# A change to a kernel

A Trainium2 kernel in Tile. Each change is traced through the code before it is run; then its result is given, and at the end why.

## The inputs

From the reference program:

~~~python
D_MODEL = 1024
BATCH = 1
SEQ = 512
DEPTH = 1
MIX_WIDTH = D_MODEL
SSM_WIDTH = MIX_WIDTH // 2
SSM_GROUP = 16
SSM_GROUPS = SSM_WIDTH // SSM_GROUP
SSM_STATE = 64
ATTN_WIDTH = MIX_WIDTH - SSM_WIDTH
HEAD_DIM = 64
N_Q_HEADS = ATTN_WIDTH // HEAD_DIM
N_KV_HEADS = 2
Q_PER_KV = N_Q_HEADS // N_KV_HEADS
KV_WIDTH = N_KV_HEADS * HEAD_DIM
IN_WIDTH = SSM_WIDTH + ATTN_WIDTH + 2 * KV_WIDTH
WINDOW = 128
BLOCK = 128
ROPE_DIM = HEAD_DIM // 4
ROPE_THETA = 500000.0
D_FF = -(-8 * D_MODEL // (3 * 256)) * 256
NORM_EPS = 1e-6
DT_MIN = 1e-3
DT_MAX = 1e-1
MASK_VALUE = -1e30
DEPTH_2 = 2
N_MIXERS = 2
N_ATTN_LAYERS = (DEPTH_2 + 1) // 2
N_HGRN_LAYERS = DEPTH_2 // 2
ATTN_HEAD_DIM = 64
ATTN_HEADS = D_MODEL // ATTN_HEAD_DIM
DILATED_PATTERNS = ((128, 1), (512, 4), (2048, 16))
N_GROUPS = len(DILATED_PATTERNS)
ROPE_THETA_2 = 10000.0
HGRN_EXPAND = 128
HGRN_HEADS = D_MODEL // HGRN_EXPAND
HGRN_DK = HGRN_EXPAND
HGRN_DV = D_MODEL // HGRN_HEADS
HGRN_CHUNK = 64
def setup_inputs(seed=0):
    out = dict(first_inputs(seed))
    for name, value in second_inputs(seed + 1).items():
        if name != "x":
            out[name + "_2"] = value
    return out
def setup_inputs(seed=0):
    import zlib
    import numpy as np
    out = dict(_drawn_inputs(seed))
    spreads = {}
    factors = {'ssm_lambda_re': 200.0,
     'b_glu': 5.164,
     'attn_sinks': 7.005,
     'hgrn_norm_g_2': 67.866,
     'lb_logits_2': 8.0,
     'ssm_lambda_im': 35.104,
     'ssm_log_dt': 40.856,
     'ssm_b_re': 48.376,
     'ssm_b_im': 48.768,
     'ssm_c_re': 48.768,
     'ssm_c_im': 48.928}
    for name, (base, spread) in spreads.items():
        noise = np.random.default_rng([zlib.crc32(name.encode()), seed]).standard_normal(out[name].shape)
        drawn = base * np.exp(spread * noise) if base else spread * noise
        out[name] = __import__('jax').numpy.asarray(drawn.astype(out[name].dtype))
    for name, factor in factors.items():
        out[name] = (out[name] * factor).astype(out[name].dtype)
    return out
~~~

## The kernel

This version passes the check below. Parts that the changes do not touch are left out, as marked.

~~~python
import math
from functools import partial
from contextlib import ExitStack
import numpy as np
import concourse.bass as bass
import concourse.tile as tile
from concourse import mybir
from concourse._compat import with_exitstack
import concourse._compat as _compat
def _warn_once_fixed(msg, *args, **kwargs):
    kwargs.pop("level", None)
_compat.warn_once_per_call_stack = _warn_once_fixed
# ... lines 13 to 20 left out
BF = mybir.dt.bfloat16
I32 = mybir.dt.int32
AF = mybir.ActivationFunctionType
OP = mybir.AluOpType
PSUM = bass.MemoryType.PSUM
S, D = 512, 1024
# ... lines 27 to 30 left out
def _two_pi():
    c1 = 6.28125
# ... lines 33 to 35 left out
def _ka(w, c0, n, k0=0, nk=8):
# ... lines 37 to 67 left out
def _attn_spec():
    def w(a):
        return a["attn_w_in_2"][0].reshape(D, 3, 3, 16, 64)
    def cat(parts, kh):
# ... lines 72 to 114 left out
class Stream:
    AHEAD, STAGE_AHEAD, SLOTS = 4, 2, 6
    def __init__(self, K, labels, dram):
        self.K, self.labels, self.dram = K, labels, dram
# ... lines 119 to 123 left out
            t = self.K.wst.tile([128, CE], F32, name="wst")
# ... lines 125 to 127 left out
    def _split(self):
        i = self.split
        K = self.K
        while self.loaded <= i + self.STAGE_AHEAD:
            self._load()
        if i < len(self.labels):
            t = self.st.pop(i)
            hi = K.wsp.tile([128, CE], FR, name="whi")
            lo = K.wsp.tile([128, CE], FR, name="wlo")
            K.nc.scalar.activation(hi, t, AF.Copy)
# ... lines 138 to 140 left out
    def prefetch(self, upto, oldest):
        while self.split <= min(upto, oldest + self.SLOTS - 1):
# ... lines 143 to 145 left out
    def take(self, *labels, ahead=AHEAD):
        i0, out = self.used, []
        for label in labels:
            i = self.used
            assert self.labels[i] == label, (self.labels[i], label)
            self.prefetch(i + ahead, i0)
            self.used += 1
# ... lines 153 to 160 stand in the diff
    for _ in range(n):
        if gen is not None and next(gen, _END) is _END:
            return None
    return gen
def proj_group0(K, h, add):
    return K.proj_group([("ao", k) for k in range(4)], [h(k) for k in range(4)], add, True, False, bank="mm", lag=2)
class Kern:
    def __init__(self, ctx, tc, ins, labels):
        self.tc, self.nc, self.ins = tc, tc.nc, ins
        e = ctx.enter_context
        self.const = e(tc.tile_pool(name="const", bufs=1))
        self.wst = e(tc.tile_pool(name="wst", bufs=3))
        self.wsp = e(tc.tile_pool(name="wsp", bufs=6))
        self.xp = e(tc.tile_pool(name="xp", bufs=1))
        self.sm = e(tc.tile_pool(name="sm", bufs=6))
        self.gp = e(tc.tile_pool(name="gp", bufs=2))
        self.dr = e(tc.tile_pool(name="dr", bufs=1, space=bass.MemoryType.DRAM))
        self.ps = e(tc.tile_pool(name="ps", bufs=1, space=PSUM))
        self.ws = Stream(self, labels, ins["wstream"])
        nc = self.nc
        self.ident = self.const.tile([128, 128], F32, name="ident")
        nc.gpsimd.dma_start(self.ident, ins["c_ident"])
# ... lines 183 to 186 left out
        self.after = ExitStack()
        self.x = None
        self.xT = None
# ... lines 190 to 197 left out
    def form_a(self, ps, w, t0, t1, xT, nk=8):
        for k in range(nk):
            self.mm3(ps, w[0][:, k, :], w[1][:, k, :], xT[0][:, k, t0:t1], xT[1][:, k, t0:t1], k == 0, k == nk - 1)
# ... lines 201 to 206 left out
    def bcast(self, name, n=D):
        t = self.gp.tile([128, n], F32, name="gb")
        a = self.ins[name]
        self.nc.scalar.dma_start(t, bass.AP(tensor=a.tensor, offset=a.offset, ap=[[0, 128], [1, n]]))
        return t
    def flush(self, n=None):
        while self.pend and (n is None or n > 0):
            self.pend.pop(0)()
            if n is not None:
                n -= 1
    def later(self, gen=None):
        if gen is not None:
            self.lag.append(gen)
# ... lines 220 to 248 left out
    def ln_tail(self, gname, bname, out=None, pool=None):
        K, nc = self, self.nc
# ... lines 251 to 253 left out
        xT = None if out is not None else self.new_xT(pool)
# ... lines 255 to 259 left out
        def norm(tb):
# ... lines 261 to 263 left out
            junk = K.xp.tile([128, D], BF, name="junk")
# ... lines 265 to 298 left out
    def ffn(self, groups, up_tiles, dn_label, hid, add, norm, last_ready=None):
        K = self
        H = {}
        xT = self.xT
# ... lines 303 to 360 left out
        K, nc = self, self.nc
# ... lines 362 to 386 left out
        self.xT = self.xT_next
    def proj_group(self, labels, hT, add, first, last, norm=None, when=0, bank="dn", lag=0):
        K = self
# ... lines 390 to 407 left out
    def attn(self, ctx):
        K, nc, tc = self, self.nc, self.tc
        mm = nc.tensor.matmul
        xT = self.xT
# ... lines 412 to 417 left out
        rot = const("rot", [128, 2, S])
# ... lines 419 to 453 left out
        def qk(hp, g):
# ... lines 455 to 458 left out
            for c in range(2):
# ... lines 460 to 466 left out
                if c:
# ... lines 468 to 470 left out
                    if g:
                        v = [x.rearrange("p c (t m) -> p c t m", t=4) for x in (a, t, s)]
                        tab = [rot[:, i].rearrange("p (m t) -> p t m", t=4)[:, None].to_broadcast([128, 2, 4, 128])
                               for i in range(2)]
                    else:
                        v, tab = [a, t, s], [rot[:, i:i + 1].to_broadcast([128, 2, S]) for i in range(2)]
# ... lines 477 to 490 left out
                v = pool.tile([128, 4, 256], F32, name="v0", bufs=2)
# ... lines 492 to 497 left out
            vn = K.gp.tile([128, 4, 256], F32, name="gb")
# ... lines 499 to 505 left out
        def att(hp):
# ... lines 507 to 518 left out
            A = slice(None)
# ... lines 520 to 564 left out
            c0 = pool.tile([128, 4, 2], F32, name="c0", bufs=2)
# ... lines 566 to 569 left out
            def scale(g, t):
# ... lines 571 to 591 left out
            def pv_(g, t):
                d = PT.pop((g, t))
                for u in range(2):
                    if (g, t, u) == (0, 0, 0):
                        continue
                    for h in range(2):
                        if g:
                            c = slice(2 * t + u, S, 4)
                            v = V12[hp][:, 2 * t + u, (g - 1) * 128 + 64 * h:(g - 1) * 128 + 64 * h + 64]
                        else:
                            c = slice(t * 128, t * 128 + 128)
# ... lines 603 to 607 left out
            scale(*units[0])
            scale(*units[1])
# ... lines 610 to 615 left out
            nc.vector.tensor_copy(c0, pb[:, 0:8].rearrange("p (b h) -> p b h", b=4))
            yield
            for n in range(len(units) + 1):
                if n < len(units):
                    tr(*units[n])
                if n + 2 < len(units):
                    scale(*units[n + 2])
# ... lines 623 to 625 left out
            if hT[0] is None:
                nc.scalar.activation(oT[:, hp, :], po, AF.Copy)
# ... lines 628 to 630 left out
        for hp in range(8):
            for n, _ in enumerate(proj(hp)):
                a = step(a, 1)
            while a is not None:
                a = step(a)
            a = att(hp)
        hT[0] = K.new_xT()
        for hp in range(7):
            if hp == 4:
                a = step(a)
            nc.scalar.activation(hT[0][0][:, hp, :], oT[:, hp, :], AF.Copy)
            nc.vector.tensor_sub(hT[0][1][:, hp, :], oT[:, hp, :], hT[0][0][:, hp, :].bitcast(F32))
        K.x = x = K.xp.tile([128, 4, D], F32, name="x")
# ... lines 644 to 646 left out
        def add(tb, half, ps, first, last):
            if last:
                fns[0](tb, half, ps, False, True, 1.0)
            else:
                xs = x[:, tb, half * 512:half * 512 + 512]
                nc.vector.scalar_tensor_tensor(xs, xs, ALPHA if first else 1.0, ps, op0=OP.mult, op1=OP.add)
        def h(k):
            return hT[0][0][:, k, :], hT[0][1][:, k, :]
        for n, _ in enumerate(proj_group0(K, h, add)):
            a = step(a, 2 if n > 2 else 1)
        while a is not None:
            a = step(a)
        inner.close()
        self.after = ExitStack()
        pr = self.after.enter_context(tc.tile_pool(name="xr0", bufs=1))
        fns.extend(K.ln_tail("ln_mix_g0", "ln_mix_b0", pool=pr))
        for _ in K.proj_group([("ao", k) for k in range(4, 8)], [h(k) for k in range(4, 8)], add, False, True, fns[1]):
            pass
        self.xT = self.xT_next
    def angles(self, pool, th, n, cos, sin):
        K, nc = self, self.nc
        k = pool.tile([128, n], F32, name="ang_k")
        nc.vector.tensor_scalar(k, th, 1.0 / (2 * math.pi), 12582912.0, op0=OP.mult, op1=OP.add)
        nc.vector.tensor_scalar(k, k, -12582912.0, None, op0=OP.add)
        for c in _TWO_PI:
            nc.vector.scalar_tensor_tensor(th, k, -c, th, op0=OP.mult, op1=OP.add)
        nc.vector.tensor_scalar(th, th, 3.1415925, -3.1415925, op0=OP.min, op1=OP.max)
        nc.vector.scalar_tensor_tensor(k, th, -1.0, th, op0=OP.mult, op1=OP.max)
        nc.vector.tensor_scalar(k, k, -1.0, math.pi / 2, op0=OP.mult, op1=OP.add)
        nc.scalar.activation(sin, th, AF.Sin)
        nc.scalar.activation(cos, k, AF.Sin)
    def mix(self, ctx):
        K, nc, tc = self, self.nc, self.tc
        mm = nc.tensor.matmul
        V, G, A = nc.vector, nc.gpsimd, nc.scalar
        c_ = ctx.enter_context(tc.tile_pool(name="mixc", bufs=1))
        long = ctx.enter_context(tc.tile_pool(name="mixl", bufs=1))
        qT = long.tile([128, 4, S], F32, name="qT")
        kT = long.tile([128, S], F32, name="kT")
        v = long.tile([128, 4, 128], F32, name="v")
        inner = ExitStack()
        pool = inner.enter_context(tc.tile_pool(name="s5", bufs=1))
        xin = pool.tile([128, 4, D], F32, name="X")
        def get_xin(tb):
            nc.sync.dma_start(xin[:, tb, :], K.ins["x"][tb * 128:(tb + 1) * 128, :])
        def load(name, shape, p=c_, dt=F32, q=nc.sync):
            t = p.tile(shape, dt, name="m_" + name)
            q.dma_start(t, K.ins[name])
            return t
        get_xin(0)
        g_pre = K.bcast("g_pre_mix")
        prm = load("s5_par", [128, 3, 16], q=A)
        pos_i = load("positions", [128, 4], dt=I32, q=G)
        inv = load("c_inv8", [128, 8], q=G)
        get_xin(1)
        K.ws._load()
        get_xin(2)
# ... lines 704 to 715 stand in the diff
        sink = load("sinks", [128, 8])
        bglu = load("b_glu", [128, 2, 4])
        gso = load("g_so", [128, 4])
        gao = load("g_ao", [128, 4])
        e16 = c_.tile([128, 16], F32, name="e16")
        V.memset(e16, math.e)
        ones = c_.tile([128, 2], F32, name="ones")
        V.memset(ones, 1.0)
        xT = K.new_xT()
        rr = {}
        def square(tb):
            ss = K.sm.tile([128, 1], F32, name="ss")
            junk = K.xp.tile([128, D], BF, name="junk")
            A.activation(junk, xin[:, tb, :], AF.Square, accum_out=ss)
            rr[tb] = K.rstd(ss, RMS_EPS, 1, 1.0 / D)
        def prenorm(tb):
            V.scalar_tensor_tensor(xin[:, tb, :], xin[:, tb, :], rr[tb][:, 0:1], g_pre, op0=OP.mult, op1=OP.mult)
# ... lines 733 to 738 left out
        dt = c_.tile([128, 16], F32, name="dt")
        G.tensor_tensor(dt, e16, prm[:, 2], op=OP.pow)
        th = c_.tile([128, 48], F32, name="th")
        cs = c_.tile([128, 2, 48], F32, name="cs")
        posf = c_.tile([128, 4], F32, name="posf")
        lr = c_.tile([128, 16], F32, name="lr")
        li = prm[:, 1]
        t16 = [c_.tile([128, 16], F32, name=f"t16_{i}") for i in range(4)]
        mag = c_.tile([128, 16], F32, name="mag")
        G.tensor_scalar(lr, prm[:, 0], -1e-4, 0.0, op0=OP.min, op1=OP.add)
        G.tensor_mul(t16[0], lr, dt)
        square(2)
        prenorm(2)
        K.transposes(xin[:, 1, :], xT, 1)
        square(3)
        V.tensor_copy(posf, pos_i)
        V.tensor_mul(th[:, 16:48].rearrange("p (t e) -> p t e", t=4), posf[:, :, None].to_broadcast([128, 4, 8]),
                     inv[:, None].to_broadcast([128, 4, 8]))
        V.tensor_mul(th[:, 0:16], li, dt)
        K.angles(c_, th, 48, cs[:, 0], cs[:, 1])
# ... lines 759 to 764 stand in the diff
        V.tensor_mul(den, lr, lr)
        V.tensor_mul(t16[2], li, li)
        V.tensor_add(den, den, t16[2])
        V.reciprocal(den, den)
        ar = c_.tile([128, 16], F32, name="ar")
        ai = c_.tile([128, 16], F32, name="ai")
        V.tensor_mul(ar, mag, c1)
        V.tensor_mul(ai, mag, s1_)
        am1 = t16[2]
        V.tensor_scalar(am1, ar, -1.0, None, op0=OP.add)
        fr = c_.tile([128, 16], F32, name="fr")
        fi = c_.tile([128, 16], F32, name="fi")
        V.tensor_mul(t16[0], am1, lr)
        V.tensor_mul(t16[3], ai, li)
        V.tensor_mul(fi, ai, lr)
        V.tensor_mul(fr, am1, li)
        V.tensor_add(t16[0], t16[0], t16[3])
        V.tensor_sub(t16[3], fi, fr)
        V.tensor_mul(fr, t16[0], den)
        V.tensor_mul(fi, t16[3], den)
        def cmul(e1, e2, outr, outi, xr, xi, yr, yi, t):
            e1.tensor_mul(t[0], xr, yr)
            e1.tensor_mul(t[1], xi, yi)
            e1.tensor_mul(t[2], xr, yi)
            e2.tensor_mul(t[3], xi, yr)
            e1.tensor_sub(outr, t[0], t[1])
            e2.tensor_add(outi, t[2], t[3])
        tb2 = K.xp.tile([128, 2, 16, 128], F32, name="x")
        tC, tS = tb2[:, 0], tb2[:, 1]
        e4 = [c_.tile([128, 16], F32, name=f"e4_{i}") for i in range(6)]
        ph = [[c_.tile([128, 16], F32, name=f"ph{n}_{i}") for i in range(2)] for n in range(2)]
        cmul(G, G, e4[0], e4[1], c1, s1_, c1, s1_, e4[2:])
        cmul(G, G, ph[0][0], ph[0][1], e4[0], e4[1], e4[0], e4[1], e4[2:])
        r4 = c_.tile([128, 16], F32, name="r4")
        G.tensor_mul(r4, mag, mag)
# ... lines 800 to 806 stand in the diff
                pr_, pi_ = ph[0]
                for o in range(0, n, 32):
                    w = min(n, 32)
                    bc = [p[:, :, None].to_broadcast([128, 16, w]) for p in (pr_, pi_)]
                    t = [t.rearrange("p a b -> p (a b)")[:, 0:16 * w].rearrange("p (g m) -> p g m", g=16) for t in tmp]
                    cmul(V, G if n > 4 else V, tC[:, :, n + o:n + o + w], tS[:, :, n + o:n + o + w],
                         tC[:, :, o:o + w], tS[:, :, o:o + w], bc[0], bc[1], t)
                    if n >= 16:
                        yield
                n *= 2
# ... lines 817 to 865 stand in the diff
            A.activation(u, p.rearrange("p (c j) -> p j c", j=4), AF.Copy)
            U[f] = u
        def make_up(f):
            u = U.pop(f)
            p = K.bank("dn", (128, 4, 128))
# ... lines 871 to 874 left out
            A.activation(UP[f], p, AF.Copy)
        def make_Pm(f):
            TP = TPs[f // 2]
            Pm = PM[f] = pool.tile([128, 2, 4, 128], F32, name="Pm", bufs=2)
            for c in range(2):
                p = K.bank("dn", (128, 4, 128))
                for q in range(4):
# ... lines 882 to 888 stand in the diff
        pu = [K.bank("mm" if f < 3 else "dn") for f in range(4)]
        def u_half(f, h):
            K.form_a(pu[f][:, 256 * h:256 * h + 256], wu[f], 256 * h, 256 * h + 256, xT)
        u_half(0, 0)
        K.transposes(xin[:, 2, :], xT, 2)
        u_half(1, 0)
        e = step(e)
        K.transposes(xin[:, 3, :], xT, 3)
# ... lines 897 to 905 stand in the diff
        e = step(e)
        u_half(1, 1)
        K.ws.more(3, 2)
        fin_u(1, pu[1])
        e = step(e)
# ... lines 911 to 913 left out
        e = step(e)
# ... lines 915 to 920 left out
        make_Pm(1)
        make_up(2)
        kbt = pool.tile([128, 2, 4, 128], F32, name="TP")
        kbs = [kbt[:, 0], kbt[:, 1]]
# ... lines 925 to 930 stand in the diff
                    mm(p[:, q, :], Pm[:, c, q, :], up[:, q, :], start=True, stop=True)
            xr, xi = X[:, 0, f], X[:, 1, f]
            fs = slice(4 * f, 4 * f + 4)
            c, s = tC[:, fs], tS[:, fs]
            V.tensor_mul(tmp[2], pi, c)
            V.tensor_mul(tmp[3], pr, s)
            V.tensor_mul(tmp[0], pr, c)
            V.tensor_mul(tmp[1], pi, s)
# ... lines 939 to 947 stand in the diff
            V.tensor_mul(tmp[0], xr, c)
            V.tensor_mul(tmp[1], xi, s)
            V.tensor_sub(xr, tmp[0], tmp[1])
            G.tensor_add(xi, tmp[2], tmp[3])
            yield
        gl, KB = [], {}
        def s5_kb(f):
            CA, f4 = CAs[f // 2], 4 * (f % 2)
            bb = b_in[:, :, 4 * f:4 * f + 4]
            kb = KB[f] = kbs[f % 2]
            p = K.bank("dn", (128, 4, 128))
            for q in range(4):
                for j in range(4):
                    o = p[32 * j:32 * j + 32, q, 32 * j:128]
                    mm(o, bb[:, 0, q], CA[:, 0, f4 + q, 0:4 - j].rearrange("p n h -> p (n h)"), start=True, stop=False)
                    mm(o, bb[:, 1, q], CA[:, 1, f4 + q, 0:4 - j].rearrange("p n h -> p (n h)"), start=False, stop=True)
            for j in range(4):
                A.activation(kb[32 * j:32 * j + 32, :, 32 * j:128], p[32 * j:32 * j + 32, :, 32 * j:128], AF.Copy)
        def s5_y(f):
            CA, f4, kb, up = CAs[f // 2], 4 * (f % 2), KB.pop(f), UP.pop(f)
            p = K.bank("mm", (128, 4, 128))
            xr, xi = X[:, 0, f], X[:, 1, f]
            for q in range(4):
                mm(p[:, q, :], kb[:, q, :], up[:, q, :], start=True, stop=False)
                mm(p[:, q, 1:128], CA[:, 0, f4 + q, 1:5].rearrange("p n h -> p (n h)"), xr[:, q, 0:127], start=False, stop=False)
                mm(p[:, q, 1:128], CA[:, 1, f4 + q, 1:5].rearrange("p n h -> p (n h)"), xi[:, q, 0:127], start=False, stop=True)
            yield
            y = yt = pool.tile([128, 4, 128], F32, name="qk", bufs=3) if f == 0 else tmp[f]
            for q in range(4):
                V.scalar_tensor_tensor(y[:, q, :], up[:, q, :], dch[:, f, q:q + 1], p[:, q, :], op0=OP.mult, op1=OP.add)
            A.activation(yt, y, AF.Gelu_apprx_tanh)
            KB[f] = yt
        def s5_z(f):
            yt = KB.pop(f)
# ... lines 982 to 986 left out
            A.activation(hi, p, AF.Copy)
            V.tensor_sub(lo, p, hi.bitcast(F32))
        def qkv():
            prev = []
            def tr(t):
                c, R = prev[0]
                p = K.bank("mm")
                for tb in range(4):
                    nc.tensor.transpose(p[:, tb * 128:tb * 128 + 128], R[tb // 2][:, tb % 2, t * 128:t * 128 + 128], K.ident)
                if c < 2:
                    A.activation(qT[:, 2 * c + t, :], p, AF.Copy)
                else:
                    V.tensor_copy(kT, p)
            for c in (2, 0, 1):
                w = K.ws.take(*[("q", c, kh) if c < 2 else ("kv", kh) for kh in range(2)])
                w = [(h.rearrange("p (k n) -> p k n", k=4), l.rearrange("p (k n) -> p k n", k=4)) for h, l in w]
                R = {}
                for t2 in range(2):
                    p = K.bank("mm", (128, 2, 256))
                    for u in range(2):
                        tb = 2 * t2 + u
                        cc = slice(tb * 128, tb * 128 + 128)
# ... lines 1009 to 1011 left out
                        if u == 0:
                            yield
                            if prev and t2:
                                for t in range(2 if c == 1 else 1):
                                    tr(t)
                    nh = 4 if c < 2 else 2
                    r = pool.tile([128, 2, 256], F32, name="qk", bufs=3)
                    R[t2] = r
                    A.activation(r[:, :, 0:64 * nh], p[:, :, 0:64 * nh], AF.Copy, scale=0.125 if c < 2 else 1.0)
# ... lines 1021 to 1038 stand in the diff
            tr(0)
            tr(1)
        PP, P2, mask_ = {}, [], []
        def scores(tb):
            P, mask = P2[0][:, tb % 2], mask_[0]
            M, NM, L, E = (c_.tile([128, 8], F32, name=n, bufs=2) for n in ("aM", "aN", "aL", "aE"))
            k0 = 128 if tb == 0 else 0
            cc = slice(tb * 128, tb * 128 + 128)
            for t2 in range(2):
                ps = [K.bank("dn", (128, 2, 256)) for c in range(2)]
                for u in range(2):
                    for c in range(2):
                        r = slice(64 * c, 64 * c + 64)
                        mm(ps[c][:, u, k0:], qT[r, 2 * t2 + u, cc], kT[r, (tb - 1) * 128 + k0:(tb + 1) * 128],
                           start=True, stop=True)
                for c in range(2):
                    for u in range(2):
                        h = 4 * c + 2 * t2 + u
                        V.tensor_tensor_reduce(P[:, h, k0:], ps[c][:, u, k0:], mask[:, k0:], op0=OP.add, op1=OP.max, scale=1.0,
                                               scalar=sink[:, h:h + 1], accum_out=M[:, h:h + 1])
                yield
            V.tensor_scalar(NM, M, -1.0, None, op0=OP.mult)
            V.tensor_sub(E, sink, M)
            A.activation(E, E, AF.Exp)
            for h in range(8):
                A.activation(P[:, h, k0:], P[:, h, k0:], AF.Exp, bias=NM[:, h:h + 1], accum_out=L[:, h:h + 1])
            PP[tb] = (P, L, E)
            yield
        def normalize(tb):
# ... lines 1068 to 1070 left out
            for h in range(8):
                V.tensor_scalar(P[:, h, (tb == 0) * 128:], P[:, h, (tb == 0) * 128:], L[:, h:h + 1], None, op0=OP.mult)
        def values(tb, new_pt):
            P = PP.pop(tb)[0]
# ... lines 1075 to 1078 left out
            for n in range(len(steps) + 1):
                if n < len(steps):
# ... lines 1081 to 1085 left out
                    if c and tb >= 2:
                        A.activation(d, p, AF.Copy)
# ... lines 1088 to 1090 left out
                if n and n % 2 == 0:
                    kb = steps[n - 1][0]
                    ds = [D_.pop(n - 2 + c) for c in range(2)]
                    for t in range(4):
                        for c in range(2):
                            r = slice(64 * c, 64 * c + 64)
# ... lines 1097 to 1099 left out
            A.activation(qT[:, :, tb * 128:tb * 128 + 128], po, AF.Copy)
        def free_u():
            make_up(3)
            mask_.append(pool.tile([128, 4, 128], F32, name="u", bufs=2).rearrange("p a b -> p (a b)")[:, 0:256])
            nc.sync.dma_start(mask_[0], K.ins["c_maskw"])
        def free_xT():
# ... lines 1106 to 1112 stand in the diff
        pts = {}
        def inner_pt(n):
            if n % 2 == 0:
                pts[0] = pool.tile([128, 2, 4, 128], F32, name="Pm", bufs=2)
            return pts[0][:, n % 2]
        parts = {"e": e, "qkv": qkv(), "CA0": make_CA(0), "CA1": make_CA(1)}
# ... lines 1119 to 1122 left out
        calls = {"u": free_u, "xT": free_xT, "tab": free_tables}
# ... lines 1124 to 1127 left out
        def run(order):
            for t in order.split():
                if t in calls:
                    calls[t]()
                else:
                    step(parts[t])
        run(_MIX_INNER)
# ... lines 1135 to 1140 left out
        def out_tile(k, y, g):
            A.activation(hT[0][:, k, :], y, AF.Copy, scale=g)
            V.scalar_tensor_tensor(hT[1][:, k, :], y, g, hT[0][:, k, :].bitcast(F32), op0=OP.mult, op1=OP.subtract)
            if k == 0:
                A.activation(sq, y, AF.Square)
            else:
                s1 = pool2.tile([128, S], F32, name="s1", bufs=1)
                A.activation(s1, y, AF.Square)
                G.tensor_add(sq, sq, s1)
        def row_rstd(tbs, parts):
            p = K.bank("mm")
            for i, tb in enumerate(tbs):
                for k in range(4):
                    for n, t in enumerate(parts):
# ... lines 1155 to 1160 left out
            return {tb: r[:, i:i + 1] for i, tb in enumerate(tbs)}
        def glu():
            for f in range(4):
# ... lines 1164 to 1167 left out
                for z in range(2):
                    p = K.bank("mm")
                    K.form_a(p, (h[:, :, z, :], l[:, :, z, :]), 0, S, gl, 4)
                    pz.append(p)
                    yield
                s = pool2.tile([128, S], F32, name="sig", bufs=1)
                A.activation(s, pz[1], AF.Sigmoid, bias=bglu[:, 1, f:f + 1])
                V.scalar_tensor_tensor(s, pz[0], bglu[:, 0, f:f + 1], s, op0=OP.add, op1=OP.mult)
# ... lines 1176 to 1192 left out
        K.x = acc = K.xp.tile([128, 4, D], F32, name="x")
# ... lines 1194 to 1207 left out
        def norm(tb):
# ... lines 1209 to 1211 left out
            junk = K.xp.tile([128, D], BF, name="junk")
# ... lines 1213 to 1218 left out
            junk = K.xp.tile([128, D], BF, name="junk")
# ... lines 1220 to 1238 left out
        for _ in K.proj_group([("wo", k) for k in range(4, 8)], [h(k) for k in range(4, 8)], add, True, False):
            pass
        tail_x[0] = K.new_xT()
        for _ in K.proj_group([("wo", k) for k in range(4)], [h(k) for k in range(4)], add, False, True, norm, 1):
            pass
        self.xT = tail_x[0]
        self.mix_close = inner
    def lower_bounds(self):
        K, nc = self, self.nc
# ... lines 1248 to 1265 left out
    def hgrn(self, ctx):
        K, nc, tc = self, self.nc, self.tc
        mm = nc.tensor.matmul
        xT = self.xT
# ... lines 1270 to 1289 left out
        SG, SM, QD, V = {}, {}, {}, {}
# ... lines 1291 to 1346 left out
        def gla(pr):
            hs = (2 * pr, 2 * pr + 1)
            v = V.pop(pr)
            KD, KD2, DEC, A, KT, ST, ON = {}, {}, {}, {}, {}, {}, {}
# ... lines 1351 to 1402 left out
            for h in hs:
# ... lines 1404 to 1414 left out
                junk = K.xp.tile([128, D], BF, name="junk")
# ... lines 1416 to 1448 left out
        for n, _ in enumerate(K.proj_group([("ho", k) for k in range(4)], [h(k) for k in range(4)], add, True, False)):
# ... lines 1450 to 1453 left out
        for _ in K.proj_group([("ho", k) for k in range(4, 8)], [h(k) for k in range(4, 8)], add, False, True, fns[1]):
            pass
        inner.close()
        self.xT = self.xT_next
    def ffn1(self, ctx):
        K, nc = self, self.nc
# ... lines 1460 to 1481 left out
        def norm(tb):
            o = acc[:, tb, :]
            ss = K.sm.tile([128, 1], F32, name="ss")
            junk = K.xp.tile([128, D], BF, name="junk")
# ... lines 1486 to 1491 left out
            K.pend.append(lambda: K.transposes(x[:, tb, :], xT, tb))
        self.ffn(ffn1_groups(), lambda j: [("gate", j), ("upp", j)], lambda j: ("dn1", j), hid, add, norm, ready)
        self.xT = self.xT_next
@with_exitstack
def body(ctx, tc, ins, labels, out, stages):
    K = Kern(ctx, tc, ins, labels)
    ctx.enter_context(tc.manual_schedule())
    nc = tc.nc
    if stages[0] != "mix":
        K.x = K.xp.tile([128, 4, D], F32, name="x")
        for tb in range(4):
            nc.sync.dma_start(K.x[:, tb, :], ins["x"][tb * 128:(tb + 1) * 128, :])
    for n, st in enumerate(stages):
# ... lines 1505 to 1530 left out
def layout(a, stages):
    a = {k: np.asarray(v) for k, v in a.items()}
    d = {"x": np.ascontiguousarray(a["x"][0])}
    spec = stream_spec(stages)
    d["wstream"] = np.stack([np.ascontiguousarray(f(a)) for _, f in spec]).reshape(len(spec), 128, CE)
    d["c_ident"] = np.eye(128, dtype=np.float32)
    inv = (np.float32(10000.0) ** (-np.arange(32, dtype=np.float32) * np.float32(2.0 / 64))).astype(np.float32)
    ang = (np.arange(S, dtype=np.float32)[:, None] * inv[None]).astype(np.float64)
    c, s = np.cos(ang).astype(np.float32), np.sin(ang).astype(np.float32)
    tab = np.stack([np.concatenate([c, c], 1), np.concatenate([-s, s], 1)])
    d["c_rot"] = np.ascontiguousarray(np.tile(tab.transpose(2, 0, 1), (2, 1, 1)))
    i, j = np.arange(128)[:, None], np.arange(128)[None]
    no = np.float32(-1e30)
    d["c_mask0"] = np.concatenate([np.where(j >= i, 0, no), np.where(j <= i, 0, no)], 1).astype(np.float32)
    d["c_mask1"] = np.where(j <= i, 0, no).astype(np.float32)
    d["c_mask2"] = np.where((j <= i) & ((i - j) % 4 == 0), 0, no).astype(np.float32)
    d["c_back"] = np.ascontiguousarray(np.stack([j == 4 * (i % 32) + r for r in range(4)], 1).astype(np.float32))
    d["c_blk"] = (i // 32 == np.arange(4)[None]).astype(np.float32)
    d["c_causal64"] = ((i <= j) & (i // 64 == j // 64)).astype(np.float32)
    d["hgrn_g"] = np.ascontiguousarray(a["hgrn_norm_g_2"][0].reshape(8, 128).T)
    d["lb_logits"] = np.ascontiguousarray(a["lb_logits_2"].reshape(2, 8, 128).transpose(2, 0, 1))
    kj = np.arange(256)[None]
    rel = i + 128 - kj
    d["c_maskw"] = np.where((rel >= 0) & (rel < 128), 0, no).astype(np.float32)
    inv8 = (np.float32(500000.0) ** (-np.arange(8, dtype=np.float32) * np.float32(2.0) / np.float32(16))).astype(np.float32)
    d["c_inv8"] = np.ascontiguousarray(np.broadcast_to(inv8, (128, 8)))
    d["positions"] = np.ascontiguousarray(a["positions"][0].reshape(4, 128).T)
    d["sinks"] = np.ascontiguousarray(np.broadcast_to(a["attn_sinks"][0], (128, 8)))
    def state(t):
        return t.reshape(16, 2, 64).transpose(1, 2, 0).reshape(128, 16)
# ... lines 1561 to 1574 stand in the diff
    d["g_ao"] = np.ascontiguousarray(a["g_attn_out"][0].reshape(8, 64)[QHEADS].reshape(4, 128).T)
    for n in ("g_pre_mix", "g_post_mix", "g_pre_ffn", "g_post_ffn"):
        d[n] = np.ascontiguousarray(a[n][0])
    for i in range(2):
        for n in ("ln_mix", "ln_ffn"):
            for k in "gb":
                d[f"{n}_{k}{i}"] = np.ascontiguousarray(a[f"{n}_{k}_2"][i])
    return d, [l for l, _ in spec]
def kernel(**inputs):
    import concourse.bacc as _bacc
    from concourse.bass_utils import run_bass_kernel_spmd as _run
    arrays, labels = layout(inputs, STAGES)
    nc = _bacc.Bacc("TRN2", target_bir_lowering=False, num_devices=1)
    ins = {n: nc.dram_tensor(f"in_{n}", v.shape, mybir.dt.from_np(v.dtype), kind="ExternalInput").ap()
           for n, v in arrays.items()}
    out = nc.dram_tensor("out_0", (S, D), F32, kind="ExternalOutput").ap()
    with tile.TileContext(nc) as tc:
        body(tc, ins, labels, out, STAGES)
    r = _run(nc, [{f"in_{n}": v for n, v in arrays.items()}], core_ids=[0])
    return np.asarray(r.results[0]["out_0"]).reshape(1, S, D)
~~~

## The check

Each version is built for the chip and then run in the instruction-level simulator with its race detector on. The run must end, and the outputs must be finite and agree with the reference within bounds. A version can fail by a data race, a semaphore race, a deadlock, NaN or inf, wrong values, a read of memory that it has not written, or a refusal by the build. The simulator fills memory that was never written with NaN and refuses most reads of bytes that still belong to an earlier tile. Tile gives a tile its slot at its first write; tiles of one tag take their slots in the order in which the code first writes them, while other ready work may be reordered; a deadlock over slots is found when the kernel is built. The race detector takes semaphore waits and drains, with what follows from them, as order. Queue order serves between TensorE's matmuls and transposes, except in the row-tile case below; on another engine it does not order a compute instruction's write after an earlier compute instruction's read, whatever the distance. It also counts as data races, when nothing orders them, two engines on one PSUM bank and 32-partition quadrant, reads included; two matmuls from different row tiles of one tiling mode into one bank and quadrant; and two Pool instructions in which different Q7 cores both read or both write the same 16 partitions, the cores being counted from each operand's start partition. A wait on an engine's compute instruction covers its earlier compute instructions. Most reads of SBUF or PSUM bytes last written under another tensor's name are refused, padding included.

## Change 1, to the kernel above

~~~diff
--- before.py
+++ after.py
@@ -153,8 +153,8 @@
             out.append(self.hl.pop(i))
         return out
 _END = object()
-_MIX_INNER = """e e CA0 e u qkv in0 qkv qkv in0 qkv in0 in1 qkv CA0 qkv in1 qkv Pm2 qkv CA0 CA0 in1 Pm3 qkv qkv qkv in2 in2
-CA0 qkv xT in2 in3 kb0 qkv in3 sc0 qkv y0 CA1 sc1 sc0 CA1 CA1 sc0 sc1 in3 kb1 sc1 n0 tab v0 CA1 v0 n1 CA1 v0
+_MIX_INNER = """e CA0 e CA0 e u qkv CA0 in0 qkv qkv in0 qkv in0 in1 qkv qkv in1 qkv Pm2 qkv in1 Pm3 qkv qkv qkv in2 in2
+qkv xT in2 in3 kb0 qkv in3 sc0 qkv CA1 y0 sc1 sc0 CA1 sc0 sc1 in3 kb1 sc1 CA1 n0 tab v0 v0 n1 v0
 y1 kb2 v0 kb3 v1 y0 y1 y2 v1 v1 z0 z1 y2 v1 y3 y3 sc2 v1 v1 z2 sc2 sc2 sc3 sc3 sc3 n2 z3"""
 _MIX_OUTER = """v2 glu v2 v2 o0 glu o1 n3 v2 o0 v2 v2 v3 o1 glu v3 glu v3 glu v3 glu glu o2 v3 v3 o2 o3 o3 glu glu"""
 def step(gen, n=1):
@@ -704,12 +704,21 @@
         get_xin(3)
         K.ws._load()
         K.ws._load()
-        b_in = load("s5_b", [128, 2, 16, 32], pool)
-        CAs, CI = [pool.tile([128, 2, 8, 5, 32], F32, name="CA")], {}
-        def get_c(h, q):
-            t = CI[h] = pool.tile([128, 2, 8, 32], F32, name="qk", bufs=3)
-            q.dma_start(t, K.ins["s5_c"][:, :, 8 * h:8 * h + 8])
-        get_c(0, nc.sync)
+        tmp = [pool.tile([128, 4, 128], F32, name=f"wt{i}") for i in range(4)]
+        b_raw, t1, t2 = (tmp[i].rearrange("p a (b h) -> p (a b) h", h=16).rearrange("p (c q) h -> p c q h", c=2)
+                         for i in (2, 0, 1))
+        nc.sync.dma_start(b_raw, K.ins["s5_b"])
+        c_raw = {0: pool.tile([128, 2, 8, 16], F32, name="qk", bufs=3)}
+        nc.sync.dma_start(c_raw[0], K.ins["s5_c"][:, :, 0:8])
+        b_in = pool.tile([128, 2, 16, 32], F32, name="bb")
+        CAs = [pool.tile([128, 2, 8, 5, 32], F32, name="CA")]
+        X = pool.tile([128, 2, 4, 4, 128], F32, name="X")
+        TPs = [pool.tile([128, 2, 8, 4, 32], F32, name="TP"),
+               X[:, :, 2:4].rearrange("p c f q (j h) -> p c (f q) j h", j=4)]
+        V.memset(TPs[0], 0.0)
+        V.memset(X[:, :, 2:4], 0.0)
+        G.memset(b_in, 0.0)
+        G.memset(CAs[0], 0.0)
         def wa(*labels, **kw):
             return [[t.rearrange("p (k m) -> p k m", k=8) for t in w] for w in K.ws.take(*labels, **kw)]
         dch = load("s5_d", [128, 4, 4])
@@ -759,6 +768,11 @@
         rc = cs[:, 0, 16:48].rearrange("p (t e) -> p t e", t=4)
         rs = cs[:, 1, 16:48].rearrange("p (t e) -> p t e", t=4)
         c1, s1_ = cs[:, 0, 0:16], cs[:, 1, 0:16]
+        rot = c_.tile([128, 2, 4, 2, 8], F32, name="rot")
+        A.activation(rot[:, 0], rc[:, :, None].to_broadcast([128, 4, 2, 8]), AF.Copy)
+        A.activation(rot[:, 1, :, 0], rs, AF.Copy, scale=-1.0)
+        A.activation(rot[:, 1, :, 1], rs, AF.Copy)
+        rot = rot.rearrange("p i t z e -> p i t (z e)")
         prenorm(3)
         G.tensor_tensor(mag, e16, t16[0], op=OP.pow)
         den = t16[1]
@@ -800,7 +814,6 @@
         G.tensor_mul(r4, r4, r4)
         G.memset(tC[:, :, 0:1], 1.0)
         G.memset(tS[:, :, 0:1], 0.0)
-        tmp = [pool.tile([128, 4, 128], F32, name=f"wt{i}") for i in range(4)]
         def tables():
             n = 1
             while n < 128:
@@ -817,49 +830,52 @@
                 if n < 128:
                     cmul(V, V, ph[1][0], ph[1][1], pr_, pi_, pr_, pi_, e4[2:])
                     ph.reverse()
-        def b8(t, h):
-            return t[:, None, 8 * h:8 * h + 8, None].to_broadcast([128, 2, 8, 32])
-        TPs = {}
-        def make_TP0():
-            TP = TPs[0] = pool.tile([128, 2, 8, 4, 32], F32, name="TP")
-            t1, t2 = (tmp[i].rearrange("p q (g m) -> p (q g) m", m=32).rearrange("p (c q) m -> p c q m", c=2)
-                      for i in range(2))
+        def make_TP():
+            roll = K.gp.tile([128, 2, 2, 16, 16], F32, name="gb")
+            a = b_raw
             for j in (3, 2, 1, 0):
-                a = b_in[:, :, 0:8] if j == 3 else TP[:, :, :, j + 1]
-                yr, yi = (fr, fi) if j == 3 else (ar, ai)
-                V.tensor_mul(t1, a, b8(yr, 0))
-                V.tensor_mul(t2, a, b8(yi, 0))
-                V.tensor_sub(TP[:, 0, :, j], t1[:, 0], t2[:, 1])
-                V.tensor_add(TP[:, 1, :, j], t1[:, 1], t2[:, 0])
+                yr, yi = (y[:, None, :, None].to_broadcast([128, 2, 16, 16])
+                          for y in ((fr, fi) if j == 3 else (ar, ai)))
+                V.tensor_mul(t1, a, yr)
+                V.tensor_mul(t2, a, yi)
+                a = roll[:, j % 2]
+                V.tensor_sub(a[:, 0], t1[:, 0], t2[:, 1])
+                V.tensor_add(a[:, 1], t1[:, 1], t2[:, 0])
+                for h in range(2):
+                    for g in range(2):
+                        r, c = slice(64 * g, 64 * g + 64), slice(16 * g, 16 * g + 16)
+                        A.activation(TPs[h][r, :, :, j, c], a[r, :, 8 * h:8 * h + 8], AF.Copy)
+                if j == 3:
+                    for g in range(2):
+                        r, c = slice(64 * g, 64 * g + 64), slice(16 * g, 16 * g + 16)
+                        A.activation(b_in[r, :, :, c], a[r], AF.Copy)
                 yield
-            G.tensor_copy(b_in[:, :, 0:8], TP[:, :, :, 3])
-        def make_TP1():
-            TP = TPs[1]
-            for j in (3, 2, 1, 0):
-                a = b_in[:, :, 8:16] if j == 3 else TP[:, :, :, j + 1]
-                yr, yi = (fr, fi) if j == 3 else (ar, ai)
+        cat = pool.tile([128, 8, 16], F32, name="cat")
+        R_tab = []
+        def make_CA(h):
+            q = slice(8 * h, 8 * h + 8)
+            arb, aib = (t[:, q, None].to_broadcast([128, 8, 16]) for t in (ar, ai))
+            d = K.gp.tile([128, 2, 8, 4, 16], F32, name="gb")
+            c0 = c_raw.pop(h)
+            G.tensor_scalar(c0[:, 1], c0[:, 1], -1.0, 0.0, op0=OP.mult, op1=OP.add)
+            for n in range(4):
+                a = d[:, :, :, n - 1] if n else c0
                 for c in range(2):
-                    o = TP[:, c, :, j]
-                    G.tensor_mul(o, a[:, c], b8_(yr, 1))
-                    G.tensor_mul(cat, a[:, 1 - c], b8_(yi, 1))
-                    (G.tensor_add if c else G.tensor_sub)(o, o, cat)
-            G.tensor_copy(b_in[:, :, 8:16], TP[:, :, :, 3])
-        cat = pool.tile([128, 8, 32], F32, name="cat")
-        def b8_(t, h):
-            return t[:, 8 * h:8 * h + 8, None].to_broadcast([128, 8, 32])
-        def make_CA(h):
-            CA = CAs[h]
-            c = CI.pop(h)
-            G.tensor_copy(CA[:, 0, :, 0], c[:, 0])
-            G.tensor_scalar(CA[:, 1, :, 0], c[:, 1], -1.0, 0.0, op0=OP.mult, op1=OP.add)
-            yield
-            for n in range(4):
-                for c in range(2):
-                    o = CA[:, c, :, n + 1]
-                    G.tensor_mul(o, CA[:, c, :, n], b8_(ar, h))
-                    G.tensor_mul(cat, CA[:, 1 - c, :, n], b8_(ai, h))
+                    o = d[:, c, :, n]
+                    G.tensor_mul(o, a[:, c], arb)
+                    G.tensor_mul(cat, a[:, 1 - c], aib)
                     (G.tensor_sub if c else G.tensor_add)(o, o, cat)
-                yield
+                if n % 2:
+                    yield
+            for g in range(2):
+                r, k = slice(64 * g, 64 * g + 64), slice(16 * g, 16 * g + 16)
+                A.activation(CAs[h][r, :, :, 0, k], c0[r], AF.Copy)
+                A.activation(CAs[h].rearrange("p c q n h -> p (c q) n h")[r, :, 1:5, k],
+                             d.rearrange("p c q n h -> p (c q) n h")[r], AF.Copy)
+            if h == 0:
+                R_tab.append(K.gp.tile([128, 2, 4, 128], F32, name="gb"))
+                G.memset(R_tab[0][:, :, :, 0:1], 0.0)
+            yield
         U, UP, PM = {}, {}, {}
         def fin_u(f, p):
             u = pool.tile([128, 4, 128], F32, name="u", bufs=2)
@@ -882,7 +898,7 @@
                     nc.tensor.transpose(p[:, q, :], TP[:, c, 4 * (f % 2) + q].rearrange("p j h -> p (j h)"), K.ident)
                 A.activation(Pm[:, c], p, AF.Copy)
         def early():
-            yield from make_TP0()
+            yield from make_TP()
             yield from tables()
         e = early()
         wu = wa(*[("u", f) for f in range(3)], ahead=0)
@@ -897,9 +913,6 @@
         e = step(e)
         u_half(2, 0)
         e = step(e)
-        X = pool.tile([128, 2, 4, 4, 128], F32, name="X")
-        TPs[1] = X[:, :, 2:4].rearrange("p c f q (j h) -> p c (f q) j h", j=4)
-        make_TP1()
         u_half(0, 1)
         fin_u(0, pu[0])
         K.ws.more(3, 1)
@@ -925,6 +938,9 @@
         G.memset(kbt, 0.0)
         def s5_in(f):
             Pm, up = PM.pop(f), UP[f]
+            R = R_tab[0][:, f % 2]
+            A.activation(R[:, :, 1:128], r4[:, 4 * f:4 * f + 4, None].to_broadcast([128, 4, 127]), AF.Copy)
+            R = R.rearrange("p q m -> p (q m)")
             pr, pi = K.bank("dn", (128, 4, 128)), K.bank("dn", (128, 4, 128))
             for c, p in ((0, pr), (1, pi)):
                 for q in range(4):
@@ -939,9 +955,8 @@
             G.tensor_sub(xi, tmp[2], tmp[3])
             V.tensor_add(xr, tmp[0], tmp[1])
             for y in (xr, xi):
-                for q in range(4):
-                    V.tensor_tensor_scan(y[:, q], r4[:, 4 * f + q:4 * f + q + 1].to_broadcast([128, 128]), y[:, q], 0.0,
-                                         op0=OP.mult, op1=OP.add)
+                y = y.rearrange("p q m -> p (q m)")
+                V.tensor_tensor_scan(y, R, y, 0.0, op0=OP.mult, op1=OP.add)
             yield
             G.tensor_mul(tmp[2], xr, s)
             G.tensor_mul(tmp[3], xi, c)
@@ -1021,18 +1036,14 @@
                     if c == 2:
                         A.activation(v[:, 2 * t2:2 * t2 + 2, :], p[:, :, 128:256], AF.Copy)
                     h = r[:, :, 0:64 * nh].rearrange("p t (h e) -> p t h e", h=nh)
-                    x1, x2 = h[:, :, :, 0:8], h[:, :, :, 8:16]
-                    q4 = K.xp.tile([128, 4, 2, 4, 8], F32, name="junk")
-                    q4 = [q4[:, i, :, 0:nh, :] for i in range(4)]
-                    ts = slice(2 * t2, 2 * t2 + 2)
-                    cb = rc[:, ts, None, :].to_broadcast([128, 2, nh, 8])
-                    sb = rs[:, ts, None, :].to_broadcast([128, 2, nh, 8])
-                    V.tensor_mul(q4[0], x1, cb)
-                    V.tensor_mul(q4[1], x2, sb)
-                    V.tensor_mul(q4[2], x2, cb)
-                    V.tensor_mul(q4[3], x1, sb)
-                    V.tensor_sub(x1, q4[0], q4[1])
-                    V.tensor_add(x2, q4[2], q4[3])
+                    q4 = K.xp.tile([128, 2, 2, 4, 16], F32, name="junk")
+                    q4 = [q4[:, i, :, 0:nh, :] for i in range(2)]
+                    x = h[:, :, :, 0:16]
+                    cb, sb = (rot[:, i, 2 * t2:2 * t2 + 2, None, :].to_broadcast([128, 2, nh, 16]) for i in range(2))
+                    V.tensor_mul(q4[0], x, cb)
+                    V.tensor_mul(q4[1][:, :, :, 0:8], x[:, :, :, 8:16], sb[:, :, :, 0:8])
+                    V.tensor_mul(q4[1][:, :, :, 8:16], x[:, :, :, 0:8], sb[:, :, :, 8:16])
+                    V.tensor_add(x, q4[0], q4[1])
                     yield
                 prev[:] = [(c, R)]
             yield
@@ -1106,7 +1117,9 @@
             P2.append(K.xp.tile([128, 2, 8, 256], F32, name="xh"))
             mo = K.xp.tile([128, 4 * D], F32, name="xl")
             CAs.append(mo[:, 0:2560].rearrange("p (c q n h) -> p c q n h", c=2, n=5, q=8))
-            get_c(1, A)
+            c_raw[1] = mo[:, 2560:2816].rearrange("p (c q h) -> p c q h", c=2, q=8)
+            A.dma_start(c_raw[1], K.ins["s5_c"][:, :, 8:16])
+            G.memset(CAs[1], 0.0)
         def free_tables():
             glt = K.xp.tile([128, 2, 4, S], FR, name="x")
             gl.extend([glt[:, 0], glt[:, 1]])
@@ -1561,14 +1574,10 @@
     ldt = np.broadcast_to(a["ssm_log_dt"][0][:, None], (32, 64))
     d["s5_par"] = np.ascontiguousarray(np.stack(
         [state(a["ssm_lambda_re"][0]), state(a["ssm_lambda_im"][0]), state(ldt)], 1))
-    def blocks(t):
-        o = np.zeros((2, 64, 16, 2, 16), np.float32)
-        t = t.reshape(16, 2, 64, 16)
-        for g in range(2):
-            o[g, :, :, g, :] = t[:, g].transpose(1, 0, 2)
-        return o.reshape(128, 16, 32)
-    d["s5_b"] = np.stack([blocks(a["ssm_b_re"][0]), blocks(a["ssm_b_im"][0])], 1)
-    d["s5_c"] = np.stack([blocks(a["ssm_c_re"][0].transpose(0, 2, 1)), blocks(a["ssm_c_im"][0].transpose(0, 2, 1))], 1)
+    def dense(t):
+        return t.reshape(16, 2, 64, 16).transpose(1, 2, 0, 3).reshape(128, 16, 16)
+    d["s5_b"] = np.stack([dense(a["ssm_b_re"][0]), dense(a["ssm_b_im"][0])], 1)
+    d["s5_c"] = np.stack([dense(a["ssm_c_re"][0].transpose(0, 2, 1)), dense(a["ssm_c_im"][0].transpose(0, 2, 1))], 1)
     d["s5_d"] = np.ascontiguousarray(np.tile(a["ssm_d"][0].reshape(4, 4, 32).transpose(2, 0, 1), (4, 1, 1)))
     d["b_glu"] = np.ascontiguousarray(a["b_glu"][0].reshape(2, 4, 128).transpose(2, 0, 1))
     d["g_so"] = np.ascontiguousarray(a["g_ssm_out"][0].reshape(4, 128).T)
~~~

### Trace

1. Hunks in order.
 - `_MIX_INNER`: the `CA0` and `CA1` steps become three each and move.
 - Head of `mix`: `tmp`, `X`, `TPs`, `CAs` are created early. `b_raw` is DMAed into `tmp[2]`, `c_raw[0]` into tag "qk". `TPs[0]`, `X[:, :, 2:4]`, `b_in`, `CAs[0]` are memset.
 - `rot` [128,2,4,2,8] is added, written by ScalarE.
 - The later `tmp` allocation is removed.
 - `make_TP` replaces `make_TP0`/`make_TP1`. `make_CA` is rewritten with `d`, and allocates `R_tab`. All three new temporaries (`roll`, `d`, `R_tab`) use tag "gb", bufs=2.
 - `early` calls `make_TP`; the mid-code `X`/`make_TP1` lines go.
 - `s5_in`: fills `R` and makes one 512-long scan per component.
 - `qkv`: rotary in four VectorE operations.
 - `free_xT`: `c_raw[1]` and `CAs[1]` both lie in `mo`.
 - `layout`: dense `s5_b`, `s5_c`.

2. Layout and shapes. `dense` gives (2,64,16,16) reshaped to (128,16,16), stacked on axis 1 to [128,2,16,16]. Partition is 64g+s. The old `blocks` put group g's rows into columns 16g..16g+15. The new copies use `r = slice(64 * g, 64 * g + 64)` with `c = slice(16 * g, 16 * g + 16)`, the same placement. `b_raw`: 4·8=32 rows of 16, split c=2, q=16, so [128,2,16,16], 512 floats, exactly one `tmp`. The source of `c_raw[0]` is [128,2,8,16], equal to its tile.

3. `make_TP` by hand. j=3: `a=b_raw`, products with `fr`, `fi` into `tmp[0]`, `tmp[1]`; the result goes to `roll[:,1]`. j=2 reads `roll[:,1]`, writes `roll[:,0]`; j=1 reads 0, writes 1; j=0 reads 1, writes 0. Does any trip read an unwritten half? No: each half is filled by `tensor_sub` and `tensor_add` (c=0 and c=1) before use. The sign pattern (t1[0]-t2[1], t1[1]+t2[0]) equals the removed code's. `b_in` receives the j=3 result, as the old `tensor_copy` from `TP[:, :, :, 3]` did. `TPs[h][r,:,:,j,c]` and `a[r,:,8h:8h+8]` are both [64,2,8,16]; off-diagonal columns hold the memset zeros.

4. Could `tables()` overwrite `b_raw` in `tmp[2]` too early? `yield from make_TP()` ends first, and `b_raw` is read only at j=3. Tables later write `tmp[0..3]` on VectorE and GpSimd; these are the same tiles, so Tile adds the waits. That closes inside `early`.

5. Step counts for `e`. Four yields in `make_TP`; tables yields once at n=16, once at n=32, twice at n=64: eight yields, nine steps to finish. Printed `e = step(e)` lines: after `u_half(1, 0)`, before and after `u_half(2, 0)`, then before `u_half(1, 1)`, after `fin_u(1, pu[1])`, and one more: six. `_MIX_INNER` gives three. Nine, and `in0`, which reads `tC` and `tmp`, follows the third. `TPs` are complete at step four, ahead of `make_Pm(1)` and of `Pm2`. `make_Pm(0)` is in left-out lines.

6. `X` shares bytes with `TPs[1]`. `TPs[1]` is a view of the same tile `X`, so no foreign name is read. Strides: c 2048, f 512, q 128, so (f q) merges at 128. Does anything write `X[:, :, 2]` or 3 before the transposes read them? `Pm2` and `Pm3` both precede the first `in2`, and `in0`/`in1` touch only indices 0 and 1. `kbt` takes the one "TP" slot after `make_Pm(1)`, the last use of `TPs[0]`.

7. `make_CA` by hand. `c0[:,1]` is negated in place. n=0 reads `c0`, writes `d[...,0]`; n=1 reads `d[...,0]`, then yields; n=3 writes `d[...,3]`, then yields; the third step copies. c=0 adds and c=1 subtracts, as before. Old `CA[n+1]` equals `d[n]`, and the copy lands in `1:5`; both sides are [64,16,4,16], (c q) merging at strides 160 and 64. Three yields, three `CA0` tokens, three `CA1` tokens. The last `CA0` precedes `kb0`; the last `CA1` precedes `kb2`, the first use of `CAs[1]`. Its first step follows `xT`, which creates `c_raw[1]`.

8. GpSimd hazards: all its operands start at partition 0 and cover 128, so each core keeps its own 16 partitions; no cross-core access arises. None of its new operands is in PSUM, which the Trainium skill's PSUM page forbids to GpSimd.

9. Tag "gb", two slots: can it lock up? First writes in order: `g_pre`, `roll`, `d`(0), `R_tab`, `d`(1). `d`(0) needs `g_pre` released; its last printed reader is `prenorm(3)`, earlier. `R_tab` is first written by `G.memset(R_tab[0][:, :, :, 0:1], 0.0)` in the third `CA0` step; it needs `roll`, whose readers end at `e` step four. `d`(1) needs `d`(0), whose copies stand just before `R_tab`. At `in3`, `R_tab` holds one; `d`(1) is first written only in the first `CA1` step, after `R_tab`'s last reader. Any `bcast` in left-out lines before then cannot be checked; the printed chain has no cycle. Each is at most 1024 floats, the size of the old tile.

10. Tag "qk", three slots. `c_raw[0]` lives to the third `CA0`, when `qkv` has taken one step, so no `r` tile is yet due. Afterwards only `r` tiles and `y` for f=0 use it in the printed lines; `c_raw[1]` no longer does. Pressure falls.

11. The scan. `in0` comes right after the third `CA0`, so `R_tab[0]` exists. `R[:, :, 0]` is zero and `R[:, :, 1:128]` is filled from `r4` [128,4,127]: 512 columns written. At flat positions 0, 128, 256, 384 the state is multiplied by 0, which reproduces four scans starting at 0.0, given finite state. f=2 refills the half used by f=0: ScalarE write after VectorE read, a tracked tile dependency. `xr` and `xi` are contiguous [128,4,128] and start at the same partition as `R`, so the VectorE quadrant hang does not apply.

12. Rotary. `rot[:,0]` holds cos twice; `rot[:,1]` holds -sin then sin. `q4[1][0:8] = x2·(-sin)`, `q4[1][8:16] = x1·sin`, and the sum gives x1cos−x2sin and x2cos+x1sin. Is x overwritten early? `V.tensor_add(x, q4[0], q4[1])` is the only write to x, after all reads. For nh=2 only `0:nh` is written and read. `junk` is 256 floats, as before.

13. `mo`: 2·8·5·32=2560 floats, then `c_raw[1]` at 2560:2816 of 4096; disjoint. Both memset and DMA need the old "xl" released; twelve `qkv` tokens precede `xT` in the old and new order. The memset precedes the block copies, so every `CAs[1]` column is defined.

14. Space: `rot` adds 512 B, `cat` shrinks from 1024 to 512 B; `bb` equals the old `m_s5_b` (4096 B). The net is zero for the printed tiles.

15. Weighing: no fault was found on printed lines. The riskiest new access is the chain in the two "gb" slots with `R_tab` held through `in3`; the release of `roll` at the end of `make_TP`, before the third `CA0`, closes it. Next is the zero-reset scan, closed by the memset of column 0. Forecast: the version should pass.

Verdict before the run: it passes the check (chance of passing: 86 in 100).

### Result

The version deadlocked.

~~~text
DeadlockException: Deadlock detected!
Tile X_124 (needed by I-127, InstMemset from kernel.py::719) is waiting for a slot of tag 'X' (without tag= or offset=, a tile's tag is its name) of pool 's5' (bufs=1); all of that tag's slots are held by X_96.
Tile wst_290 (needed by I-291, InstDMACopy from kernel.py::125) is waiting for a slot of tag 'wst' (without tag= or offset=, a tile's tag is its name) of pool 'wst' (bufs=3); all of that tag's slots are held by wst_107, wst_111, wst_113.
If the tiles on a line above must be live at the same time, raise bufs= for their tag or give some of them another tag.
  line 1600, in kernel: with tile.TileContext(nc) as tc:
~~~

## Trying a fix

The message says that X_124, first written by the memset at line 719, waits for the single slot of tag 'X' in pool 's5', held by X_96. X_96 is `xin = pool.tile([128, 4, D], F32, name="X")`: the new `X` has the same name, hence its slot. Change 1 moved its first write, `V.memset(X[:, :, 2:4], 0.0)`, ahead of every `prenorm` and of `K.transposes(xin[:, 3, :], xT, 3)`. Those `prenorm` operations stand behind the memset on VectorE, so `xin` is never released. The wst_290 line is likely a consequence: the splits that free wst_107, wst_111 and wst_113 cannot finish while VectorE is stopped. A repair must write `X` after the last transpose of `xin`, yet before the first `e` step, which fills `TPs[1]`. A second slot would cost 16 KiB per partition.

~~~diff
--- before.py
+++ after.py
@@ -713,9 +713,6 @@
         b_in = pool.tile([128, 2, 16, 32], F32, name="bb")
         CAs = [pool.tile([128, 2, 8, 5, 32], F32, name="CA")]
-        X = pool.tile([128, 2, 4, 4, 128], F32, name="X")
-        TPs = [pool.tile([128, 2, 8, 4, 32], F32, name="TP"),
-               X[:, :, 2:4].rearrange("p c f q (j h) -> p c (f q) j h", j=4)]
+        TPs = [pool.tile([128, 2, 8, 4, 32], F32, name="TP")]
         V.memset(TPs[0], 0.0)
-        V.memset(X[:, :, 2:4], 0.0)
         G.memset(b_in, 0.0)
         G.memset(CAs[0], 0.0)
@@ -909,6 +906,9 @@
         K.transposes(xin[:, 2, :], xT, 2)
         u_half(1, 0)
+        K.transposes(xin[:, 3, :], xT, 3)
+        X = pool.tile([128, 2, 4, 4, 128], F32, name="X")
+        TPs.append(X[:, :, 2:4].rearrange("p c f q (j h) -> p c (f q) j h", j=4))
+        V.memset(X[:, :, 2:4], 0.0)
         e = step(e)
-        K.transposes(xin[:, 3, :], xT, 3)
         e = step(e)
         u_half(2, 0)
~~~

All printed readers of `xin` now precede the first write of `X`, so X_96 can be released, and `TPs` has two entries before `make_TP` starts. The nine `e` steps keep their count, and no PSUM user changes order because these steps use no bank. Remaining risks are faults hidden by the deadlock, such as the two "gb" slots against left-out lines. These weigh less than the closed cycle. Chance of passing: 80 in 100.

The patched version passed the check.

The run confirms that writing `X` after the last transpose of `xin` ends the deadlock; the `wst` wait went too, without a patch of its own. It does not test the two hunks apart, show the room for a second slot, or run on a chip. The patch cures the fault. It gives up `X`'s early memset and the first `e` step ahead of `K.transposes(xin[:, 3, :], xT, 3)`. A separate tag for `X` is another place to mend, so the try's "must" holds only while the slot is shared; it needs the same 16 KiB per partition as a second slot, and was not run.

## Why change 1 failed

Tiles of one tag in one pool share its `bufs` slots, and without `tag=` or `offset=` a tile's tag is its name; the message and Tile's own behaviour both say so. A tile takes its slot at its first write and can take an occupied one only when the holder's last access is done.

Before change 1, `X` was made after the last printed transpose of `xin`, so the shared slot was free by then. That place in the text was the protection. In the patched version the slot is still shared.

On a chip. The build stops while the instructions are being ordered, so no program exists and nothing reaches a chip.

The trace in hindsight. Step 6 stopped short: "`TPs[1]` is a view of the same tile `X`, so no foreign name is read" is true, but the step asked only who reads and writes `X`'s bytes, and never who holds the slot at the first write. Step 1 recorded that `X` is created early without setting down its tag, and steps 9 and 10 ran the slot check only for "gb" and "qk". The assumption was that `X` had a slot of its own.

The printed `name="X"` of `xin` speaks against that, and the removed lines, which had `X` after the transposes, showed what the old place protected. Step 15 therefore ranked the wrong tag as riskiest.

The counts in steps 5, 9, 12, 13 and 14 hold on recount. Step 14's space sum holds too, but a fitting total says nothing of slot order.

To carry over. When a change moves a tile's first write earlier, look up every tile of the same tag in that pool, the tag being the name without `tag=` or `offset=`. Where all the tag's slots are held at that point, check that no remaining access of the holder waits behind the new first write, by its place on the same engine where `tc.manual_schedule()` keeps the written order, or through a chain of results.
